# A change to a kernel

A Trainium2 kernel in Tile. Each change is traced through the code before it is run; then its result is given, and at the end why.

## The inputs

From the reference program:

~~~python
D_MODEL = 1024
BATCH = 1
SEQ = 128
DEPTH = 2
DEC_BATCH = 1
DEC_SEQ = 512
PAST_LEN = 128
GRID_W = 64
FNET_GROUPS = 4
FNET_GDIM = 64
FNET_WIDTH = FNET_GROUPS * FNET_GDIM
RET_HEADS = 6
RET_DK = 64
RET_DV = 64
HG_HEADS = 6
HG_DK = 64
HG_DV = 64
RET_WIDTH = RET_HEADS * RET_DV
HG_WIDTH = HG_HEADS * HG_DV
MIX_WIDTH = FNET_WIDTH + RET_WIDTH + HG_WIDTH
IN_SIZES = (FNET_WIDTH,
            RET_HEADS * RET_DK, RET_HEADS * RET_DK, RET_WIDTH, RET_WIDTH,
            HG_HEADS * HG_DK, HG_HEADS * HG_DK, HG_HEADS * HG_DK, HG_WIDTH, HG_WIDTH)
IN_WIDTH = sum(IN_SIZES)
D_FF = -(-(8 * D_MODEL) // (3 * 256)) * 256
CHUNK = 64
ROPE_BASE = 10000.0
LN_EPS = 1e-5
N_MOD = 6
ALPHA = (2 * DEPTH) ** 0.25
BETA = (8 * DEPTH) ** -0.25
kernel_name = "hybrid_fnet_retnet_hgrn2_diffusion_step"
_drawn_inputs = setup_inputs
def setup_inputs(seed: int = 0) -> dict:
    key = jax.random.key(seed)
    ks = jax.random.split(key, 17)
    f32 = jnp.float32
    def nrm(k, shape, s):
        return s * jax.random.normal(k, shape, f32)
    base_decay = np.log(-np.log(1.0 - 2.0 ** (-5.0 - np.arange(RET_HEADS))))
    return {
        "x_prompt": nrm(ks[0], (BATCH, SEQ, D_MODEL), 1.0),
        "x_sample": nrm(ks[1], (DEC_BATCH, DEC_SEQ, D_MODEL), 1.0),
        "c": nrm(ks[2], (DEC_BATCH, D_MODEL), 1.0),
        "state_ret": nrm(ks[3], (DEC_BATCH, DEPTH, 2, RET_HEADS, RET_DK, RET_DV), 0.5),
        "state_hgrn": nrm(ks[4], (DEC_BATCH, DEPTH, 2, HG_HEADS, HG_DK, HG_DV), 0.5),
        "c_ctx": nrm(ks[5], (D_MODEL,), 1.0),
        "w_mod": nrm(ks[6], (DEPTH, D_MODEL, N_MOD * D_MODEL), 0.5 * D_MODEL ** -0.5),
        "b_mod": nrm(ks[7], (DEPTH, N_MOD * D_MODEL), 0.02),
        "w_in": nrm(ks[8], (DEPTH, D_MODEL, IN_WIDTH), D_MODEL ** -0.5),
        "w_out": nrm(ks[9], (DEPTH, MIX_WIDTH, D_MODEL), BETA * MIX_WIDTH ** -0.5),
        "ret_log_decay": jnp.asarray(base_decay, f32) + nrm(ks[10], (DEPTH, 2, RET_HEADS), 0.05),
        "hg_lower_bound": nrm(ks[11], (2, DEPTH, HG_HEADS * HG_DK), 1.0),
        "ln_g": 1.0 + nrm(ks[12], (DEPTH, 2, D_MODEL), 0.02),
        "ln_b": nrm(ks[13], (DEPTH, 2, D_MODEL), 0.02),
        "w_gate": nrm(ks[14], (DEPTH, D_MODEL, D_FF), D_MODEL ** -0.5),
        "w_up": nrm(ks[15], (DEPTH, D_MODEL, D_FF), D_MODEL ** -0.5),
        "w_down": nrm(ks[16], (DEPTH, D_FF, D_MODEL), BETA * D_FF ** -0.5),
    }
def setup_inputs(seed=0):
    import zlib
    import numpy as np
    out = dict(_drawn_inputs(seed))
    spreads = {}
    factors = {'state_ret': 7.103, 'state_hgrn': 169.257}
    for name, (base, spread) in spreads.items():
        noise = np.random.default_rng([zlib.crc32(name.encode()), seed]).standard_normal(out[name].shape)
        drawn = base * np.exp(spread * noise) if base else spread * noise
        out[name] = __import__('jax').numpy.asarray(drawn.astype(out[name].dtype))
    for name, factor in factors.items():
        out[name] = (out[name] * factor).astype(out[name].dtype)
    return out
~~~

## The kernel

This version passes the check below. Parts that the changes do not touch are left out, as marked.

~~~python
from collections import deque
from contextlib import ExitStack
import concourse.bass as bass
import concourse.tile as tile
from concourse import mybir
from concourse._compat import with_exitstack
F32 = mybir.dt.float32
F32R = mybir.dt.float32r
BF16 = mybir.dt.bfloat16
U8 = mybir.dt.uint8
AF = mybir.ActivationFunctionType
ALU = mybir.AluOpType
L = 2
D = 1024
T = 640
NK = 8
NFF = 22
GROUPS = (((0, 4), (4, 4), (8, 4), (12, 4), (16, 6)), ((0, 6), (6, 5), (11, 5), (16, 6)))
ALPHA = float((2 * L) ** 0.25)
EPS = 1e-5
P = dict(pf=(0,), hf=0, hf4=2, vr0=1.0, vr=3.0, ew=5, lm=3, beg=12.0, dve=7.9, pace0=2.8, pace1=3.3, pace2=2.9, r=6.5, b=6.5, lev=2.4, v=6.1, hn=2.9, mixm=6.0, co=3.5, rco=4.0, rcs=3.0, norm=3.0)
HALVES = ((0, 256), (256, 384))
HH = (slice(0, 512), slice(512, 1024))
SWAP16 = [i ^ 16 for i in range(32)]
def pick(t2, p0, p1, off, dims):
    b = t2[p0:p1, 0:1]
    return bass.AP(b.tensor, b.offset + off, [list(list(b.ap)[0])] + [list(d) for d in dims])
class Slots:
    def __init__(self):
        self.rings, self.idle, self.held, self.size, self.n = {}, {}, {}, {}, 0
    def add(self, pool, kind, size, n, own=False):
        for i in range(n):
            self.rings[self.n] = (pool.ring(size, name=f"{kind}_{i}"), own)
            self.idle.setdefault(kind, deque()).append((self.n, self.n))
            self.n += 1
        self.size[kind] = size // 4
    def drop(self, *kinds):
        for kind in kinds:
            self.idle[kind] = deque(e for e in self.idle[kind] if not self.rings[e[1]][1])
    def lasting(self, kind):
        return [e for e in self.idle[kind] if not self.rings[e[1]][1]]
    def move(self, kind, to):
        e = self.lasting(kind)[0]
        self.idle[kind].remove(e)
        self.idle.setdefault(to, deque()).append(e)
        self.size[to] = self.size[kind]
    def view(self, kind, i, name, shape, dt):
        t = self.rings[i][0].tile([128, self.size[kind]], dt, name=name)
        n = 1
        for d in shape[1:]:
            n *= d
        v = t[:, 0:n]
        if len(shape) > 2:
            ax = "abcd"[:len(shape) - 1]
            v = v.rearrange(f"p ({' '.join(ax)}) -> p {' '.join(ax)}", **dict(zip(ax, shape[1:])))
        self.held[id(v)] = (kind, i, v)
        return v
    def get(self, kind, name, shape, dt=F32):
        assert self.idle[kind], f"no {kind} for {name}: {[n for n in self.names(kind)]}"
        return self.view(kind, self.idle[kind].popleft()[1], name, shape, dt)
    def names(self, kind):
        return [str(v.tensor.name) for k, i, v in self.held.values() if k == kind]
    def again(self, t, name, shape, dt=F32):
        kind, i, _ = self.held.pop(id(t))
        return self.view(kind, i, name, shape, dt)
    def rot(self, kind, name, shape, dt=F32):
        i = self.idle[kind].popleft()[1]
        self.idle[kind].append((self.n, i))
        v = self.view(kind, i, name, shape, dt)
        del self.held[id(v)]
        return v
    def free(self, *tiles):
        for t in tiles:
            kind, i, _ = self.held.pop(id(t))
            self.n += 1
            self.idle[kind].append((self.n, i))
    def oldest(self, kinds):
        return min((k for k in kinds if self.idle.get(k)), key=lambda k: self.idle[k][0])
    def can(self, **need):
        return all(sum(len(self.idle.get(c, ())) for c in (("wh", "vh") if k == "W" else (k,))) >= (n() if callable(n) else n)
                   for k, n in need.items())
class Order:
    def __init__(self):
        self.now = 0.0
        self.threads = []
    def pe(self, us):
        self.now += us
    def start(self, gen):
        self.threads.append([gen, 0.0, None])
# ... lines 90 to 103 left out
    def due(self, most=6):
        while most > 0 and self.step():
            most -= 1
    def finish(self):
        while self.threads:
            if not self.step():
                t = [th[1] for th in self.threads if th[1] > self.now]
                assert t, "threads wait for each other"
                self.now = min(t)
class Kernel:
    def __init__(self, ctx, tc, a, outs):
        self.tc, self.nc, self.a, self.outs = tc, tc.nc, a, outs
        nc = tc.nc
        PS = bass.MemoryType.PSUM
        self.const = ctx.enter_context(tc.tile_pool(name="const", bufs=1))
        self.wp = ctx.enter_context(tc.tile_pool(name="wp", bufs=1))
        self.actp = ctx.enter_context(tc.tile_pool(name="actp", bufs=1))
        self.psp = ctx.enter_context(tc.tile_pool(name="psp", bufs=8, space=PS))
        dram = ctx.enter_context(tc.tile_pool(name="dram", bufs=1, space=bass.MemoryType.DRAM))
        self.mem = Slots()
        self.get, self.free, self.can = self.mem.get, self.mem.free, self.mem.can
        self.mem.add(self.wp, "wr", 4096, 2)
        self.mem.add(self.wp, "wh", 4096, 4)
        self.mem.add(self.wp, "wl", 4096, 4)
        self.mem.add(self.actp, "ax", 4 * T, 16)
        self.mem.add(self.actp, "m4", 4096, 8)
        self.xd = dram.tile([T, D], F32, name="xd")
        self.gd = dram.tile([L, 2, 2, D], F32, name="gd")
        c = self.const
        def load(name, shape, eng=nc.gpsimd):
            t = c.tile(list(shape), F32, name=name)
            eng.dma_start(t, a[name])
            return t
        self.cvec = load("cvec", [128, NK, 2], nc.sync)
        self.ident = load("ident", [128, 128], nc.scalar)
        self.bmf = load("bmf", [128, L, 6, NK], nc.scalar)
        self.bonesr = c.tile([128, 128], F32R, name="bonesr")
        nc.gpsimd.dma_start(self.bonesr, a["bones"])
        self.bones = self.bonesr.bitcast(F32)
        self.lda = load("lda", [128, L, 2, 6])
        self.ldc = load("ldc", [128, L, 3, 2])
        self.hlb = load("hlb", [128, 2, 2, 3])
        self.mhalf = c.tile([128, 1], F32, name="mhalf")
        nc.vector.memset(self.mhalf, -0.5)
        self.epsc = c.tile([128, 1], F32, name="epsc")
        nc.vector.memset(self.epsc, EPS)
        self.jb = c.tile([128, 512], BF16, name="jb")
        self.modV = c.tile([128, L, 6, 2, NK], F32, name="modV")
    def ps(self, name):
        return self.psp.tile([128, 512], F32, tag="ps", name=name, bufs=8)
    def ax(self, name, dt=F32R):
        return self.get("ax", name, (128, T), dt)
    def hts(self, name):
        return [self.actp.tile([128, NK, T], F32R, tag=f"hT{i}", name=f"{name}{i}", bufs=1) for i in range(2)]
    def split(self, raw, hi, lo, eng=None):
        self.nc.scalar.copy(hi, raw)
        (eng or self.nc.vector).tensor_tensor(lo, raw, hi.bitcast(F32), ALU.subtract)
    def loadw(self, src, kind=None, eng=None):
        kind = kind or self.mem.oldest(("wh", "vh"))[0]
        raw = self.mem.rot("wr", "wraw", (128, 1024))
        self.nc.sync.dma_start(raw, src)
        hi, lo = self.get(kind + "h", "whi", (128, 1024), F32R), self.get(kind + "l", "wlo", (128, 1024), F32R)
        self.split(raw, hi, lo, eng)
        return hi, lo
    def mm3(self, out, lh, ll, rh, rl, first, last):
        mm = self.nc.tensor.matmul
        mm(out, lh, rh, start=first, stop=False)
        mm(out, lh, rl, start=False, stop=False)
        mm(out, ll, rh, start=False, stop=last)
    def fm_half(self, w, hT, h, name):
        ps = self.ps(name)
        c0, n = HALVES[h]
        for k in range(NK):
            ks = slice(k * 128, (k + 1) * 128)
            self.mm3(ps[:, :n], w[0][:, ks], w[1][:, ks], hT[0][:, k, c0:c0 + n], hT[1][:, k, c0:c0 + n],
                     k == 0, k == NK - 1)
        return ps
    def silu_c(self, rp):
        nc = self.nc
        cvec = self.cvec
        cs = rp.tile([128, NK, 32], F32, name="cs")
        nc.vector.memset(cs, 0.0)
        csg = rp.tile([128, NK, 2], F32, name="csg")
        nc.scalar.activation(out=csg, in_=cvec, func=AF.Sigmoid)
        nc.vector.tensor_tensor(cs[:, :, 0:2], csg, cvec, ALU.mult)
        return cs
    def modulation0_k(self, ps, cs, wm, k):
        for j in range(4):
            c0 = 512 * (k % 2) + 128 * j
            self.nc.tensor.matmul(ps[32 * j:32 * j + 32, 0:128], cs[:, k, :], wm[:, c0:c0 + 128],
                                  start=(k == 0), stop=(k == NK - 1), tile_position=(0, 32 * j))
    def modulation0_rows(self, rp, ps):
        rows = rp.tile([128, 128], F32, tag="mrows", name="mrows", bufs=2)
        self.nc.vector.tensor_copy(rows, ps[:, 0:128])
        return rows
    def modulation0(self, rows, q):
        nc = self.nc
        pt = self.ps("modpt")
        nc.tensor.transpose(pt[:, 0:128], rows, self.ident)
        ks = slice(2 * q, 2 * q + 2)
        for w in range(2):
            src = pt[:, 0:128].rearrange("p (w b s) -> p w s b", w=2, b=2)[:, w, 0:2, :]
            nc.vector.tensor_tensor(self.modV[:, 0, w, :, ks], src,
                                    self.bmf[:, 0, w, ks].unsqueeze(1).to_broadcast([128, 2, 2]), ALU.add)
        v = self.modV[:, 0, 1, :, ks]
        nc.vector.tensor_scalar(v, v, 1.0, None, ALU.add)
    def modulation(self, l, which, pace, dve):
        nc = self.nc
        keep = self.tc.keep_in_program_order
        again = self.mem.again
        yield lambda: self.can(ax=5)
        csb = [self.get("ax", "csb", (128, 512)) for _ in range(2)]
        wts = deque(self.get("ax", "wm", (128, 512)) for _ in range(3))
        acc = self.const.tile([128, 6, 2, 2, NK], F32, name="acc", tag="acc", bufs=1)
        ahead, tails = deque(), deque()
        def load(h, n, k):
            wt = again(wts.popleft(), "wm", (128, 512))
            wts.append(wt)
            r0 = (which[n] * NK + k) * 128
            keep(nc.sync.dma_start(wt, self.a["w_modT"][l, r0:r0 + 128, h * 512:(h + 1) * 512]))
            ahead.append((h, n, k, wt))
        def finish_tails(left):
            while len(tails) > left:
                t, d = tails.popleft()
                keep(nc.scalar.activation(out=t, in_=t, func=AF.Copy, accum_out=d))
        for h in range(2):
            for s in range(2):
                csb[s] = again(csb[s], "csb", (128, 512))
                nc.sync.dma_start(csb[s], self.a["crow"][s, h * 512:(h + 1) * 512].unsqueeze(0).to_broadcast([128, 512]))
                j = again(wts.popleft(), "junk", (128, 512))
                wts.append(j)
                nc.scalar.activation(out=j, in_=csb[s], func=AF.Sigmoid)
                nc.vector.tensor_tensor(csb[s], csb[s], j, ALU.mult)
                yield -pace
            pieces = deque((h, n, k) for n in range(len(which)) for k in range(NK))
            load(*pieces.popleft())
            while ahead:
                if pieces:
                    load(*pieces.popleft())
                yield -pace
                _, n, k, wt = ahead.popleft()
                d = [acc[:, n, h, s, k:k + 1] for s in range(2)]
                keep(nc.vector.scalar_tensor_tensor(self.jb, wt, 1.0, csb[0], ALU.mult, ALU.mult, accum_out=d[0]))
                if dve:
                    nc.vector.scalar_tensor_tensor(self.jb, wt, 1.0, csb[1], ALU.mult, ALU.mult, accum_out=d[1])
                else:
                    nc.gpsimd.tensor_tensor(wt, wt, csb[1], ALU.mult)
                    tails.append((wt, d[1]))
                    finish_tails(1)
            finish_tails(0)
        for n, w in enumerate(which):
            v = self.modV[:, l, w]
            nc.vector.tensor_tensor(v, acc[:, n, 0], acc[:, n, 1], ALU.add)
            nc.vector.tensor_tensor(v, v, self.bmf[:, l, w].unsqueeze(1).to_broadcast([128, 2, NK]), ALU.add)
            if w in (1, 4):
                nc.vector.tensor_scalar(v, v, 1.0, None, ALU.add)
            if w in (2, 5):
                nc.gpsimd.dma_start(self.gd[l, w // 3].rearrange("s (k f) -> f (s k)", f=128),
                                    v.rearrange("p s k -> p (s k)"))
        self.free(*csb, *wts)
        self.mark(("mod", l, which[-1]))
    def ln_rs(self, sp, st):
        nc = self.nc
        ag = sp.tile([128, 2], F32, tag="bnag", name="bnag", bufs=2)
        nc.vector.bn_aggr(ag, st)
        ve = sp.tile([128, 1], F32, tag="bnve", name="bnve", bufs=2)
        nc.gpsimd.tensor_scalar(ve, ag[:, 1:2], EPS, None, ALU.add)
        rs = sp.tile([128, 1], F32, tag="bnrs", name="bnrs", bufs=2)
        nc.gpsimd.tensor_tensor(rs, ve, self.mhalf, ALU.pow)
        return ag, rs
    def ln_scale(self, sp, st):
        ag, rs = self.ln_rs(sp, st)
        nm = sp.tile([128, 1], F32, tag="bnnm", name="bnnm", bufs=2)
        self.nc.vector.tensor_scalar(nm, ag[:, 0:1], rs, -1.0, ALU.mult, ALU.mult)
        return rs, nm
    def stats(self, sp):
        return sp.tile([128, 2, 6], F32, tag="bnst", name="bnst", bufs=4)
    def norm(self, sp, x, st):
        nc = self.nc
        rs, nm = self.ln_scale(sp, st)
        xn = sp.tile([128, D], F32, tag="y", name="xn", bufs=2)
        for h in range(2):
            nc.scalar.activation(out=xn[:, HH[h]], in_=x[:, HH[h]], func=AF.Identity, scale=rs, bias=nm)
        return xn
    def norm_T(self, sp, l, which, t, xn, hT, fast, parts=((0, 4), (4, 4))):
        nc = self.nc
        s = 1 if t == 4 else 0
        for k0, n in parts:
# ... lines 292 to 295 left out
            hf = sp.tile([128, n, 128], F32, tag="hf", name="hf", bufs=2)
# ... lines 297 to 306 left out
            (nc.vector if fast else nc.gpsimd).tensor_tensor(hT[1][:, k0:k0 + n, t * 128:(t + 1) * 128], hf,
                                                             hs.bitcast(F32), ALU.subtract)
    def unit(self, fn, needs=(), us=2.6, mem=None):
        self.units.append((fn, tuple(needs), us, mem or {}))
    def have(self, *keys):
        return all(self.at.get(k, 1e18) <= self.o.now for k in keys)
    def mark(self, key, us=0.0):
        self.at[key] = self.o.now + us
    def run_units(self, ahead=6):
        o = self.o
        while self.units:
            o.due()
            for i, (fn, needs, us, mem) in enumerate(self.units[:ahead]):
                if self.have(*needs) and self.can(**mem):
                    del self.units[i]
                    fn()
                    o.pe(us)
                    break
            else:
                if not o.step():
                    o.now += 0.25
                    assert o.now < 1e5, ("no unit gets ready", self.units[0][1:], {k: len(v) for k, v in self.mem.idle.items()})
    def tm_weights(self, l, g):
        return [self.loadw(self.a["w_tm"][l, g, j]) for j in range(2)]
    def tm_part(self, ps, t, ws, hT, half):
        for k in range(4 * half, 4 * half + 4):
            wh, wl = ws[half]
            ks = slice((k % 4) * 256, (k % 4 + 1) * 256)
            ts = slice(t * 128, (t + 1) * 128)
            self.mm3(ps[:, 0:256], hT[0][:, k, ts], hT[1][:, k, ts], wh[:, ks], wl[:, ks], k == 0, k == NK - 1)
    def tm_unit(self, l, g, t, ws, hT):
        ps = self.ps("tps")
        for half in range(2):
            self.tm_part(ps, t, ws, hT, half)
        if g == 3:
            self.mark(("V", l, g, t), P["v"])
            self.nc.scalar.copy(self.Us[:, t, :] if t < 4 else self.Up, ps[:, 0:256])
        else:
            self.tm_out(l, g, t, ps, 2)
    def tm_out(self, l, g, t, ps, n):
        self.mark(("V", l, g, t), P["v"])
        for j in range(n):
            i = 2 * g + j
            dst = (self.VH[i] if i < 3 else self.VR[i - 3])[:, t, :]
            (self.nc.scalar.copy if j % 2 else self.nc.vector.tensor_copy)(dst, ps[:, j * 128:(j + 1) * 128])
    def tm_part0(self, ps, t, w, hT, q):
        ts = slice(t * 128, (t + 1) * 128)
        for k in (2 * q, 2 * q + 1):
            ks = slice((k % 2) * 512, (k % 2 + 1) * 512)
            self.mm3(ps, hT[0][:, k, ts], hT[1][:, k, ts], w[0][:, ks], w[1][:, ks], k == 0, k == NK - 1)
    def v_tiles(self, names):
        return [self.get("ax", n, (128, 5, 128)) for n in names]
    def tm_units(self, l, g, hT, needs=()):
        ws = {}
        def one(t):
            if g not in ws:
                ws[g] = self.tm_weights(l, g)
            self.tm_unit(l, g, t, ws[g], hT)
            if t == 4:
                for w in ws[g]:
                    self.free(*w)
        for t in range(5):
            self.unit(lambda t=t: one(t), [("hT", l, t)] + list(needs), 2.6, {"W": 2} if t == 0 else None)
    def mixers(self, l, hT, mp):
        nc, a, o = self.nc, self.a, self.o
        self.mp = mp
        wa = a["w_fm"][l]
        mem = self.mem
        mem.add(mp, "m4", 4096, 4, True)
        mem.add(mp, "m3", 3072, 6, True)
        mem.add(mp, "m2", 2048, 8, True)
        self.raws, self.mix = [None] * 6, [None] * NK
        mskf = self.m4("mskf", (128, 7, 128))
        nc.sync.dma_start(mskf, a["masks"])
        self.msk = mp.tile([128, 7, 128], U8, name="msk")
        nc.vector.tensor_copy(self.msk, mskf)
        self.free(mskf)
        self.forget_bounds(l)
        self.PF, self.PK = self.m3("PF", (128, 2, 3, 128)), self.m3("PK", (128, 2, 3, 128))
        self.Pq = self.m2("Pq", (128, 3, 128))
        self.Us, self.Up = self.m4("Us", (128, 4, 256)), self.m2("Up", (128, 256))
        self.hg = {}
        if l == 0:
            o.start(self.modulation(0, (2, 3, 4), P["pace0"], True))
        w = {}
        def half(i, h, name, us):
            if h == 0:
                w[i] = self.loadw(wa[i])
            ps = self.fm_half(w[i], hT, h, name)
            if h:
                self.free(*w[i])
            return ps
        hn = [[("hT", l, 0), ("hT", l, 1)], [("hT", l, 2), ("hT", l, 3), ("hT", l, 4)]]
        def b_unit(c, i, h):
            ps = half(3 * c + i, h, f"p{i}", 0)
            if i == 0 and h == 0:
                self.hg[c] = (self.m4("F", (128, 2, 512)), self.m4("K", (128, 2, 512)), self.m2("q"))
            F, K, q = self.hg[c]
            cols = slice(h * 256, (h + 1) * 256)
            if i < 2:
                parts = [(ps[:, 0:256], F[:, 1 - i, cols], K[:, i, cols])]
                if h:
                    parts.append((ps[:, 256:384], self.PF[:, 1 - i, c, :], self.PK[:, i, c, :]))
                for src, f, k in parts:
                    nc.scalar.activation(out=f, in_=src, func=AF.Sigmoid)
                    nc.scalar.activation(out=k, in_=src, func=AF.Sigmoid, scale=-1.0)
                if h and l > 0:
                    om, lb = self.om[:, i, c:c + 1], self.lb[:, i, c:c + 1]
                    for f in (F[:, 1 - i, :], self.PF[:, 1 - i, c, :]):
# ... lines 416 to 418 left out
            else:
# ... lines 420 to 422 left out
                if h:
                    self.mark(("B", c), P["b"])
        def r_unit(c, i, h):
            ps = half(9 + 2 * c + i, h, "prq", 0)
            sc = 1.0 if i == 0 else 0.125
            if h == 0:
                if c == 0 and i == 0:
                    self.decays(l)
                    self.RP = [self.get("ax", n, (128, 5, 128)) for n in ("rqP", "rkP")]
                self.rqk[c, i] = self.m2("rx")
            x = self.rqk[c, i]
            nc.scalar.activation(out=x[:, h * 256:(h + 1) * 256], in_=ps[:, 0:256], func=AF.Copy, scale=sc)
            if h:
# ... lines 436 to 442 left out
                if i:
                    self.mark(("R", c), P["r"])
                if i and c == 2:
                    self.free(self.rope)
        def e_unit(i, h):
# ... lines 448 to 463 left out
        def add(fn, n, *args, needs=(), mem=({}, {})):
            def run(h):
                fn(*args, h)
                self.mark(("u", l, fn, *args, h))
            first = []
            if n > 1 and args != (0, 0):
                c, i = args
                first = [("u", l, fn, c, i - 1, 1) if i else ("u", l, fn, c - 1, n - 1, 1)]
            for h in range(2):
                self.unit(lambda h=h: run(h), hn[h] + list(needs) + (first if h == 0 else [("u", l, fn, *args, 0)]),
                          2.6 if h == 0 else 3.9, dict(mem[h], W=1) if h == 0 else mem[h])
# ... lines 475 to 487 left out
        def early_weights():
            for n, k in enumerate(self.korder):
                i = max(0, n - 2)
                yield lambda: ("u", l, e_unit, min(P["ew"] + i, 5), 0) in self.at and self.can(W=2 if n < 7 else 1)
                self.wo[k] = self.loadw(a["w_out"][l, k * 128:(k + 1) * 128, :])
        def more_room():
            yield lambda: self.have(("Hdone",), ("Rdone",), ("Fdone",))
            for _ in range(4):
                yield lambda: len(mem.lasting("m4")) >= 2
                mem.move("m4", "vh")
                mem.move("m4", "vl")
# ... lines 499 to 513 left out
    def m4(self, name, shape=(128, 1024), dt=F32):
        return self.get("m4", name, shape, dt)
    def m3(self, name, shape=(128, 768), dt=F32):
        return self.get("m3", name, shape, dt)
    def m2(self, name, shape=(128, 512), dt=F32):
        return self.get("m2", name, shape, dt)
    def forget_bounds(self, l):
# ... lines 521 to 523 left out
        mxv = mp.tile([128, 2, 3], F32, name="mxv")
        nc.vector.tensor_tensor(mxv, hlb[:, :, 0, :], hlb[:, :, 1, :], ALU.max)
        ex = mp.tile([128, 2, 2, 3], F32, name="ex")
# ... lines 527 to 529 left out
        sm = mp.tile([128, 2, 3], F32, name="sm")
# ... lines 531 to 534 left out
        self.lb = mp.tile([128, 2, 3], F32, name="lbv")
        nc.vector.tensor_tensor(self.lb, ex[:, :, 0, :], ex[:, :, 1, :], ALU.add)
        nc.vector.tensor_tensor(self.lb, self.lb, ex[:, :, 0, :], ALU.subtract)
        self.om = mp.tile([128, 2, 3], F32, name="om")
        nc.vector.tensor_scalar(self.om, self.lb, -1.0, 1.0, ALU.mult, ALU.add)
    def decays(self, l):
# ... lines 541 to 543 left out
        ct_ = mp.tile([128, 2], F32, name="ctab")
# ... lines 545 to 547 left out
        ea = mp.tile([128, 2, 6], F32, name="ea")
        nc.scalar.activation(out=ea, in_=self.lda[:, l], func=AF.Exp)
        nc.vector.tensor_scalar(ea, ea, -1.0, None, ALU.mult)
        ec = mp.tile([128, 3, 2], F32, name="ec")
        nc.scalar.activation(out=ec, in_=self.ldc[:, l], func=AF.Exp)
        nc.vector.tensor_scalar(ec, ec, -1.0, None, ALU.mult)
        self.gam = mp.tile([128, 3, 2], F32, name="gam")
        nc.scalar.activation(out=self.gam, in_=ec, func=AF.Exp, scale=128.0)
        self.zt = mp.tile([128, 2, 6], F32, name="zt")
# ... lines 557 to 563 left out
        DT = self.DT = self.m3("DT", (128, 6, 128))
# ... lines 565 to 598 left out
    def new_states(self, l, kind, ct):
        S = self.m4("S", (128, 2, 4, 128))
        self.nc.gpsimd.memset(S, 0.0)
        self.nc.sync.dma_start(S[:, :, 0, :], self.a["s0"][l, kind, ct])
        if kind == 0:
            self.center(S[:, :, 0, :], S[:, :, 0, :], 4)
        return S
# ... lines 606 to 632 left out
    def center(self, out, x, n):
        nc = self.nc
        m = self.mp.tile([128, 8], F32, tag="cmean", name="cmean", bufs=1)[:, 0:n]
        xv, ov = (v.rearrange("p a (h v) -> p a h v", h=2) for v in (x, out))
        m4 = m.rearrange("p (a h) -> p a h", h=2)
        nc.vector.tensor_reduce(m4, xv, axis=mybir.AxisListType.X, op=ALU.add)
        nc.vector.scalar_tensor_tensor(ov, m4.unsqueeze(3).to_broadcast([128, n // 2, 2, 64]), -1.0 / 64, xv,
                                       ALU.mult, ALU.add)
    def hgrn(self, l, ct):
# ... lines 642 to 646 left out
        if ct is None:
            bases = (self.PF, self.PK, self.Pq)
            F, K = (t.rearrange("p d c w -> p d (c w)") for t in (self.PF, self.PK))
# ... lines 650 to 654 left out
        W = nu * 128
# ... lines 656 to 659 left out
        AT = self.m4("AT", (128, 2, nu, 128))
# ... lines 661 to 664 left out
        def composite(lev):
            s = 1 << lev
            C = self.mem.again(Cs.popleft(), "C", (128, W))
            Cs.append(C)
            nc.scalar.copy(pick(C, 0, 128, 0, [[2 * s, W // s // 2], [s, 2], [1, s]]),
                           pick(Kf, 0, 128, 0, [[2 * s, W // s // 2], [W + s, 2], [1, s]]))
            return C
        C = composite(0)
# ... lines 673 to 683 left out
        S = None
        for lev in range(7):
# ... lines 686 to 700 left out
            if lev < 6:
                C = composite(lev + 1)
# ... lines 703 to 715 left out
            if lev == 4 and ct is not None:
                yield lambda: self.can(m4=1)
                S = self.new_states(l, 1, ct)
# ... lines 719 to 724 left out
        KT = self.m3("KT", (128, 2, 3, 128))
# ... lines 726 to 743 left out
    def prompt_v(self, c):
        t, i = self.RP[c // 2], 3 + c % 2
        return t[:, i:i + 1, :]
    def retention(self, l, ct):
# ... lines 748 to 767 left out
        KT = self.m3("KT", (128, 2, 3, 128))
# ... lines 769 to 776 left out
        AT = self.m4("AT", (128, 2, nu, 128))
# ... lines 778 to 784 left out
        if ct is not None:
# ... lines 786 to 791 left out
            S = self.new_states(l, 0, ct)
            V = self.VR[ct]
# ... lines 794 to 809 left out
    def head_norms(self, l, kind):
# ... lines 811 to 814 left out
        HV = ((0, 320), (320, 320))
# ... lines 816 to 843 left out
    def fourier(self, l):
        nc, a, mp = self.nc, self.a, self.mp
        yield lambda: self.have(*(("V", l, 3, t) for t in range(5))) and self.can(m4=3, m3=3, ax=2)
        U = self.Us
# ... lines 848 to 910 left out
    def feed(self, l, fp):
        nc, a, o = self.nc, self.a, self.o
        korder, wo = self.korder, self.wo
        xr = fp.tile([128, 5, D], F32, name="xr")
        for t in range(5):
            nc.sync.dma_start(xr[:, t, :], (a["x"] if l == 0 else self.xd)[t * 128:(t + 1) * 128, :])
        def pin(ins, late):
            if late:
                self.tc.keep_in_program_order(ins)
        def gates(g):
            r = []
            for s in range(2):
                gt = fp.tile([128, D], F32, tag="gate", name="gate", bufs=2)
                pin(nc.sync.dma_start(gt, self.gd[l, g, s, :].unsqueeze(0).to_broadcast([128, D])), g)
                r.append(gt)
            return r
        def lnpar(i):
            r = []
            for nm in ("ln_g", "ln_b"):
                v = fp.tile([128, D], F32, tag=nm, name=nm)
                pin(nc.sync.dma_start(v, a[nm][l, i, :].unsqueeze(0).to_broadcast([128, D])), i)
                r.append(v)
            return r
        def residual(t, h, ps, g, first, st=None):
            x, gt = xr[:, t, HH[h]], g[1 if t == 4 else 0]
            nc.vector.tensor_tensor(ps, ps, gt[:, HH[h]], ALU.mult)
            if first:
                nc.vector.scalar_tensor_tensor(x, x, ALPHA, ps, ALU.mult, ALU.add)
            else:
                nc.vector.tensor_tensor(x, x, ps, ALU.add)
            if st is not None:
                nc.vector.bn_stats(st[:, h, :], x)
        def post(t, x, st, par, key, which, hT, dst):
# ... lines 944 to 946 left out
            y = fp.tile([128, D], F32, tag="y", name="y", bufs=2)
            mu = fp.tile([128, 1], F32, tag="bnmu", name="bnmu", bufs=2)
# ... lines 949 to 952 left out
            for h in range(2):
# ... lines 954 to 956 left out
                elif fast:
                    nc.sync.dma_start(dst[:, HH[h]], x[:, HH[h]])
            if dst is not None and not (hT is None and fast):
                nc.gpsimd.dma_start(dst, x)
            if hT is None:
                return
            xn = self.norm(fp, x, st)
            begin = max(o.now, self.dve)
            self.dve = begin + P["dve"]
            def later():
                yield begin + P["beg"] - o.now
                for part in ((0, 4), (4, 4)):
                    with self.tc.high_priority(offset=2000):
                        self.norm_T(fp, key[1], which, t, xn, hT, fast, (part,))
                    o.pe(0.45)
                    if not fast and part[0] == 0:
                        yield 0.1
                self.mark(key, P["norm"])
            o.start(later())
        g1 = gates(0)
# ... lines 977 to 979 left out
        def o_unit(t, hs):
            ps = {h: self.ps("ops") for h in hs}
            ts = slice(t * 128, (t + 1) * 128)
            for n, k in enumerate(korder):
                for h in hs:
                    self.mm3(ps[h], self.mix[k][0][:, ts], self.mix[k][1][:, ts], wo[k][0][:, HH[h]], wo[k][1][:, HH[h]],
                             n == 0, n == NK - 1)
            o.pe(5.2 * len(hs))
            if t == 4:
                for k in korder:
                    self.free(*wo[k], *self.mix[k])
            with self.tc.high_priority(offset=2000):
                if 0 in hs:
                    sts[t] = self.stats(fp)
                for h in hs:
                    residual(t, h, ps[h], g1, True, sts[t])
                if 1 in hs:
                    post(t, xr[:, t, :], sts[t], par0, ("h2", l, t), 3, h2, None)
        mixed = [("mix", l, k) for k in range(NK)]
        for t in range(5):
            for hs in ((0, 1),) if t in (0, 4) else ((0,), (1,)):
                self.unit(lambda t=t, hs=hs: o_unit(t, hs), mixed if t == 0 else (), 0.0)
        self.run_units()
        g2 = []
        par1 = []
        def later_modulation():
            yield lambda: ("gu", 0, P["lm"]) in self.at
            yield from self.modulation(0, (5,), P["pace1"], False)
            yield from self.modulation(1, range(6), P["pace2"], False)
        if l == 0:
            o.start(later_modulation())
        hT = self.hts("hT") if l < L - 1 else None
        acts, wd, sgs, wgu = {}, {}, {}, {}
        hn = [[("h2", l, 0), ("h2", l, 1)], [("h2", l, 2), ("h2", l, 3), ("h2", l, 4)]]
        def gu_unit(f, h):
            if f not in wgu:
                wgu[f] = (self.loadw(a["w_gate"][l, f]), self.loadw(a["w_up"][l, f], eng=nc.gpsimd if f in P["pf"] else None))
                sgs[f] = fp.tile([128, T], F32, tag="sg", name="sg", bufs=1)
            c0, n = HALVES[h]
            pg = self.fm_half(wgu[f][0], h2, h, "pg")
            pu = self.fm_half(wgu[f][1], h2, h, "pu")
            self.mark(("gu", l, f))
            sg = sgs[f][:, c0:c0 + n]
            nc.scalar.activation(out=sg, in_=pg[:, :n], func=AF.Sigmoid)
            nc.vector.tensor_tensor(sg, sg, pg[:, :n], ALU.mult)
            nc.vector.tensor_tensor(sg, sg, pu[:, :n], ALU.mult)
            if h:
                for w in wgu.pop(f):
                    self.free(*w)
                acts[f] = (self.ax("ah"), self.ax("al"))
                self.split(sgs[f], *acts[f])
                wd[f] = self.loadw(a["w_down"][l, f * 128:(f + 1) * 128, :])
        def d_unit(gi, t, hs):
            f0, n = GROUPS[l][gi]
            if not g2:
                g2.extend(gates(1))
                par1.extend(lnpar(1))
            ps = {h: self.ps("dps") for h in hs}
            ts = slice(t * 128, (t + 1) * 128)
            for f in range(f0, f0 + n):
                for h in hs:
                    self.mm3(ps[h], acts[f][0][:, ts], acts[f][1][:, ts], wd[f][0][:, HH[h]], wd[f][1][:, HH[h]],
                             f == f0, f == f0 + n - 1)
            o.pe(0.65 * n * len(hs))
            if t == 4 and 1 in hs:
                for f in range(f0, f0 + n):
                    self.free(*wd.pop(f), *acts.pop(f))
            final = gi == len(GROUPS[l]) - 1
            with self.tc.high_priority(offset=2000 if final else 0):
                if final and 0 in hs:
                    sts[t] = self.stats(fp)
                for h in hs:
                    residual(t, h, ps[h], g2, gi == 0, sts[t] if final else None)
                if final and 1 in hs:
                    last(t, xr[:, t, :], sts[t])
        def last(t, x, st):
            if l < L - 1:
                post(t, x, st, par1, ("hT", l + 1, t), 0, hT, self.xd[t * 128:(t + 1) * 128, :])
            else:
                post(t, x, st, par1, None, 0, None,
                     self.outs["ys"][t * 128:(t + 1) * 128, :] if t < 4 else self.outs["yp"])
        for gi, (f0, n) in enumerate(GROUPS[l]):
            for f in range(f0, f0 + n):
                for h in range(2):
                    self.unit(lambda f=f, h=h: gu_unit(f, h), hn[h] + ([("gu", l, f)] if h else []), 5.2 if h == 0 else 7.8,
                              {"W": 2} if h == 0 else {"ax": 2})
            if gi < len(GROUPS[l]) - 1:
                for t in range(5):
                    self.unit(lambda gi=gi, t=t: d_unit(gi, t, (0, 1)), [("mod", 0, 5)] if l == 0 else (), 0.0)
                self.run_units(ahead=4 if gi == 0 else 1)
        self.run_units(ahead=1)
        gi = len(GROUPS[l]) - 1
        if l < L - 1:
            self.VH, self.VR = self.v_tiles(("VH0", "VH1", "VH2")), self.v_tiles(("VR0",))
        for t in range(5):
            for hs in ((0, 1),) if t == 0 else ((0,), (1,)):
                self.unit(lambda t=t, hs=hs: d_unit(gi, t, hs), (), 0.0)
        if l < L - 1:
            ws, left = {}, {0: 5, 1: 5}
            def tm2(g, t):
                if g not in ws:
                    ws[g] = self.tm_weights(l + 1, g)
                    self.mark(("tm2", g))
                self.tm_unit(l + 1, g, t, ws[g], hT)
                left[g] -= 1
                if not left[g]:
                    for w in ws[g]:
                        self.free(*w)
            for g in range(2):
                for t in range(5):
                    self.unit(lambda g=g, t=t: tm2(g, t), [("hT", l + 1, t)] + ([("tm2", g)] if t else []),
                              2.6, {"W": 2} if t == 0 else None)
        self.run_units(ahead=10)
        o.finish()
        for kind in ("vh", "vl"):
# ... lines 1095 to 1098 left out
def trunk(ctx: ExitStack, tc: tile.TileContext, a, outs):
    ctx.enter_context(tc.manual_schedule(engines={mybir.EngineType.PE}))
    K = Kernel(ctx, tc, a, outs)
    nc = tc.nc
    K.o, K.units, K.at, K.dve, K.kv = Order(), [], {}, 0.0, nc.gpsimd
    hT = K.hts("hT")
    with tc.tile_pool(name="ini", bufs=1) as ip:
        K.VH, K.VR = K.v_tiles(("VH0", "VH1", "VH2")), K.v_tiles(("VR0",))
        cs = K.silu_c(ip)
        for kind in ("vh", "vh", "vl", "vl"):
            K.mem.move("m4", kind)
        xts, wms, ws = [], [], []
        wmem = deque(K.get("m4", "wm", (128, 1024)) for _ in range(4))
        def load_x(*ts):
            for t in ts:
                xt = ip.tile([128, D], F32, tag="x0", name="x0", bufs=5)
                nc.sync.dma_start(xt, a["x"][t * 128:(t + 1) * 128, :])
                xts.append(xt)
        load_x(*range(5))
        for q in range(4):
            for kp in range(4):
                if kp % 2:
                    w = K.mem.again(wmem.popleft(), "wm", (128, 1024)) if q > 1 else wmem.popleft()
                    wmem.append(w)
                else:
                    w = ip.tile([128, 1024], F32, tag="wm", name="wm", bufs=4)
                nc.sync.dma_start(w, a["w_mod0"][q, kp])
                wms.append(w)
            ws.append(K.loadw(a["w_tm0"][q], "wwvv"[q]))
        for t in range(5):
            st = K.stats(ip)
# ... lines 1130 to 1135 left out
        def weights(q, *ks):
            if mps[q] is None:
                mps[q] = K.ps("modps")
            for k in ks:
                K.modulation0_k(mps[q], cs, wms[4 * q + k // 2], k)
        def norm(t, q):
            K.norm_T(ip, 0, 0, t, xts[t], hT, t % 2 == 0, ((2 * q, 2),))
        def part(t, q):
            if q == 0:
                pss[t] = K.ps("tps")
            K.tm_part0(pss[t], t, ws[q], hT, q)
            if q == 3:
                K.tm_out(0, 0, t, pss[t], 4)
                K.mark(("V", 0, 1, t), P["v"])
# ... lines 1150 to 1172 left out
    for l in range(L):
        K.VR += K.v_tiles(("VR1", "VR2"))
        with tc.tile_pool(name=f"M{l}", bufs=1) as mp:
            K.mixers(l, hT, mp)
        with tc.tile_pool(name=f"F{l}", bufs=1) as fp:
            hT = K.feed(l, fp)
def _tables():
    import numpy as np
    f = np.float32
    def r12(v):
        v = np.ascontiguousarray(v, f)
        b = v.view(np.uint32)
        b = (b + np.uint32(0x7FF) + ((b >> np.uint32(12)) & np.uint32(1))) & np.uint32(0xFFFFF000)
        return b.view(f)
    t = {}
    t["ident"] = np.eye(128, dtype=f)
    t["bones"] = np.kron(np.eye(2), np.full((64, 64), 1.0 / 64)).astype(f)
    i = np.arange(128)
    rel = i[None, :] - i[:, None]
    t["rtab"] = np.stack([np.maximum(rel, 0), np.maximum(-rel, 0), np.tile(i + 1, (128, 1)), np.tile(128 - i, (128, 1))],
                         1).astype(f)
    t["ctab"] = np.stack([127 - i, i], 1).astype(f)
    m = []
    for lev in range(7):
        b = i >> lev
        m.append((b[:, None] != b[None, :]) & ((b >> 1)[:, None] == (b >> 1)[None, :]))
    t["masks"] = np.stack(m, 1).astype(f)
    inv = np.power(f(10000.0), -np.arange(0, 32, 2, dtype=f) / f(32)).astype(f)
# ... lines 1201 to 1206 left out
    def two_parts(v):
        v = v.astype(f)
        h = r12(v)
        return np.stack([h, v - h])
    dft = np.zeros((2, 2, 128, 2, 512), f)
    tt, kk = np.arange(256), np.arange(256)
    for par in range(2):
        w = 2 * np.pi * ((tt[:, None] * (2 * kk + par)[None, :]) % 512) / 512
        m = np.concatenate([np.cos(w), np.sin(w)], 1) / np.sqrt(512.0)
        dft[par] = two_parts(m.reshape(2, 128, 512).transpose(1, 0, 2))
    t["dft"] = dft
    w = 2 * np.pi * ((i[:, None] * i[None, :]) % 128) / 128
    t["dftp"] = (np.concatenate([np.cos(w), np.sin(w)], 1) / np.sqrt(128.0)).astype(f)
    n = np.arange(64)
    w = 2 * np.pi * ((n[:, None] * n[None, :]) % 64) / 64
    c64 = np.stack([np.kron(np.eye(2), np.cos(w) / 8), np.kron(np.eye(2), -np.sin(w) / 8)], 1).astype(f)
    t["c64"] = c64
    t["c64r"] = np.ascontiguousarray(two_parts(c64).transpose(1, 0, 2, 3))
    return t
def _arrange(x_prompt, x_sample, c, state_ret, state_hgrn, c_ctx, w_mod, b_mod, w_in, w_out,
             ret_log_decay, hg_lower_bound, ln_g, ln_b, w_gate, w_up, w_down):
    import numpy as np
    def n(v):
        return np.asarray(v)
    r = dict(_tables())
    r["x"] = np.concatenate([n(x_sample)[0], n(x_prompt)[0]], 0)
    r["cvec"] = np.stack([n(c)[0], n(c_ctx)], -1).reshape(8, 128, 2).transpose(1, 0, 2)
    r["crow"] = np.stack([n(c)[0], n(c_ctx)])
    r["w_mod0"] = n(w_mod)[0, :, :2 * D].reshape(4, 2, 128, 2, 4, 256).transpose(4, 0, 2, 1, 3, 5).reshape(4, 4, 128, 1024)
    r["w_modT"] = n(w_mod).transpose(0, 2, 1)
    r["bmf"] = n(b_mod).reshape(L, 6, NK, 128).transpose(3, 0, 1, 2)
    w = n(w_in).reshape(L, 8, 128, 3712)
    o_uf, o_rq, o_rk, o_rv, o_rg, o_hq, o_ff, o_fb, o_hi, o_hg = (
        0, 256, 640, 1024, 1408, 1792, 2176, 2560, 2944, 3328)
    tiles = []
    for ct in range(3):
        tiles += [o_ff + 128 * ct, o_fb + 128 * ct, o_hq + 128 * ct]
    for ct in range(3):
        tiles += [o_rq + 128 * ct, o_rk + 128 * ct]
    tiles += [o_hg + 128 * ct for ct in range(3)] + [o_rg + 128 * ct for ct in range(3)]
    r["w_fm"] = np.stack([w[:, :, :, o:o + 128].transpose(0, 2, 1, 3).reshape(L, 128, 1024) for o in tiles], 1)
    tm = np.concatenate([w[..., o_hi:o_hi + 384], w[..., o_rv:o_rv + 384], w[..., 0:256]], -1)
    r["w_tm"] = tm.reshape(L, 2, 4, 128, 4, 256).transpose(0, 4, 1, 3, 2, 5).reshape(L, 4, 2, 128, 1024)
    r["w_tm0"] = tm[0, :, :, :512].reshape(4, 2, 128, 512).transpose(0, 2, 1, 3).reshape(4, 128, 1024)
    r["w_out"] = n(w_out)
    for k, v in (("w_gate", w_gate), ("w_up", w_up)):
        r[k] = n(v).reshape(L, 8, 128, NFF, 128).transpose(0, 3, 2, 1, 4).reshape(L, NFF, 128, 1024)
    r["w_down"] = n(w_down)
    ld = n(ret_log_decay)
    r["lda"] = np.broadcast_to(ld[None], (128, L, 2, 6))
    r["ldc"] = np.repeat(ld.reshape(L, 2, 3, 2).transpose(3, 0, 2, 1), 64, axis=0)
    r["hlb"] = n(hg_lower_bound).reshape(2, L, 3, 128).transpose(3, 0, 1, 2)
    r["ln_g"], r["ln_b"] = n(ln_g), n(ln_b)
    s0 = np.zeros((L, 2, 3, 128, 2, 128), np.float32)
    for i, st in enumerate((n(state_ret)[0], n(state_hgrn)[0])):
        v = st.reshape(L, 2, 3, 2, 64, 64)
        for hh in range(2):
            s0[:, i, :, 64 * hh:64 * hh + 64, :, 64 * hh:64 * hh + 64] = v[:, :, :, hh].transpose(0, 2, 3, 1, 4)
    r["s0"] = s0
    return {k: np.ascontiguousarray(v) for k, v in r.items()}
_OUTS = {"yp": (128, D), "ys": (512, D), "sr": (L, 2, 6, 64, 64), "sh": (L, 2, 6, 64, 64)}
def kernel(**inputs):
    import concourse.bacc as _bacc
    import numpy as _np
    from concourse.bass_utils import run_bass_kernel_spmd as _run
    nc = _bacc.Bacc("TRN2", target_bir_lowering=False, num_devices=1)
    arrays, args, outs = {}, {}, {}
    for k, v in _arrange(**inputs).items():
        arrays[f"in_{k}"] = v
        args[k] = nc.dram_tensor(f"in_{k}", v.shape, mybir.dt.from_np(v.dtype), kind="ExternalInput").ap()
    for k, s in _OUTS.items():
        outs[k] = nc.dram_tensor(f"out_{k}", s, F32, kind="ExternalOutput").ap()
# ... lines 1279 to 1281 left out
    shapes = {"yp": (1, 128, D), "ys": (1, 512, D), "sr": (1, L, 2, 6, 64, 64), "sh": (1, L, 2, 6, 64, 64)}
    return tuple(_np.asarray(r[f"out_{k}"]).reshape(shapes[k]) for k in ("yp", "ys", "sr", "sh"))
~~~

## The check

Each version is built for the chip and then run in the instruction-level simulator with its race detector on. The run must end, and the outputs must be finite and agree with the reference within bounds. A version can fail by a data race, a semaphore race, a deadlock, NaN or inf, wrong values, a read of memory that it has not written, or a refusal by the build. The simulator fills memory that was never written with NaN and refuses most reads of bytes that still belong to an earlier tile. Tile gives a tile its slot at its first write; tiles of one tag take their slots in the order in which the code first writes them, while other ready work may be reordered; a deadlock over slots is found when the kernel is built.

## Change 1, to the kernel above

~~~diff
--- before.py
+++ after.py
@@ -18,7 +18,7 @@
 GROUPS = (((0, 4), (4, 4), (8, 4), (12, 4), (16, 6)), ((0, 6), (6, 5), (11, 5), (16, 6)))
 ALPHA = float((2 * L) ** 0.25)
 EPS = 1e-5
-P = dict(pf=(0,), hf=0, hf4=2, vr0=1.0, vr=3.0, ew=5, lm=3, beg=12.0, dve=7.9, pace0=2.8, pace1=3.3, pace2=2.9, r=6.5, b=6.5, lev=2.4, v=6.1, hn=2.9, mixm=6.0, co=3.5, rco=4.0, rcs=3.0, norm=3.0)
+P = dict(pf=(0,), hf=0, hf4=2, vr0=1.0, vr=3.0, ew=5, lm=3, beg=12.0, dve=7.9, pace0=3.4, pace2=3.6, r=6.5, b=6.5, lev=2.4, v=6.1, hn=2.9, mixm=6.0, co=3.5, rco=4.0, rcs=3.0, norm=3.0)
 HALVES = ((0, 256), (256, 384))
 HH = (slice(0, 512), slice(512, 1024))
 SWAP16 = [i ^ 16 for i in range(32)]
@@ -181,7 +181,7 @@
     def silu_c(self, rp):
         nc = self.nc
         cvec = self.cvec
-        cs = rp.tile([128, NK, 32], F32, name="cs")
+        cs = self.cs = self.const.tile([128, NK, 32], F32, name="cs")
         nc.vector.memset(cs, 0.0)
         csg = rp.tile([128, NK, 2], F32, name="csg")
         nc.scalar.activation(out=csg, in_=cvec, func=AF.Sigmoid)
@@ -207,6 +207,51 @@
                                     self.bmf[:, 0, w, ks].unsqueeze(1).to_broadcast([128, 2, 2]), ALU.add)
         v = self.modV[:, 0, 1, :, ks]
         nc.vector.tensor_scalar(v, v, 1.0, None, ALU.add)
+    def modulation_pe(self, l, which, pace):
+        nc = self.nc
+        keep = self.tc.keep_in_program_order
+        again = self.mem.again
+        yield lambda: self.can(ax=5)
+        slots = deque(self.get("ax", "wm", (128, 512)) for _ in range(5))
+        pieces = deque((w, h, k) for w in which for h in range(2) for k in range(NK))
+        ahead = deque()
+        def load():
+            w, h, k = pieces.popleft()
+            wt = again(slots.popleft(), "wm", (128, 512))
+            slots.append(wt)
+            keep(nc.sync.dma_start(wt, self.a["w_modn"][2 * (w - 2) + h, k]))
+            ahead.append((w, h, k, wt))
+        for _ in range(4):
+            load()
+        while ahead:
+            yield -pace
+            w, h, k, wt = ahead.popleft()
+            if k == 0:
+                ps = self.ps("modps")
+            for j in range(4):
+                nc.tensor.matmul(ps[32 * j:32 * j + 32, 0:128], self.cs[:, k, :], wt[:, 128 * j:128 * j + 128],
+                                 start=(k == 0), stop=(k == NK - 1), tile_position=(0, 32 * j))
+            self.o.pe(0.3)
+            if pieces:
+                load()
+            if k < NK - 1:
+                continue
+            rows = self.const.tile([128, 128], F32, tag="mrows", name="mrows", bufs=2)
+            nc.vector.tensor_copy(rows, ps[:, 0:128])
+            yield -1.5
+            pt = self.ps("modpt")
+            nc.tensor.transpose(pt[:, 0:128], rows, self.ident)
+            self.o.pe(0.11)
+            v = self.modV[:, l, w, :, 4 * h:4 * h + 4]
+            nc.vector.tensor_tensor(v, pt[:, 0:128].rearrange("p (j s) -> p s j", j=4)[:, 0:2, :],
+                                    self.bmf[:, l, w, 4 * h:4 * h + 4].unsqueeze(1).to_broadcast([128, 2, 4]), ALU.add)
+            if w in (1, 4):
+                nc.vector.tensor_scalar(v, v, 1.0, None, ALU.add)
+            if w in (2, 5) and h:
+                nc.gpsimd.dma_start(self.gd[l, w // 3].rearrange("s (k f) -> f (s k)", f=128),
+                                    self.modV[:, l, w].rearrange("p s k -> p (s k)"))
+        self.free(*slots)
+        self.mark(("mod", l, which[-1]))
     def modulation(self, l, which, pace, dve):
         nc = self.nc
         keep = self.tc.keep_in_program_order
@@ -220,7 +265,7 @@
             wt = again(wts.popleft(), "wm", (128, 512))
             wts.append(wt)
             r0 = (which[n] * NK + k) * 128
-            keep(nc.sync.dma_start(wt, self.a["w_modT"][l, r0:r0 + 128, h * 512:(h + 1) * 512]))
+            keep(nc.sync.dma_start(wt, self.a["w_modT"][r0:r0 + 128, h * 512:(h + 1) * 512]))
             ahead.append((h, n, k, wt))
         def finish_tails(left):
             while len(tails) > left:
@@ -387,7 +432,7 @@
         self.Us, self.Up = self.m4("Us", (128, 4, 256)), self.m2("Up", (128, 256))
         self.hg = {}
         if l == 0:
-            o.start(self.modulation(0, (2, 3, 4), P["pace0"], True))
+            o.start(self.modulation_pe(0, (2, 3, 4, 5), P["pace0"]))
         w = {}
         def half(i, h, name, us):
             if h == 0:
@@ -1004,10 +1049,8 @@
         par1 = []
         def later_modulation():
             yield lambda: ("gu", 0, P["lm"]) in self.at
-            yield from self.modulation(0, (5,), P["pace1"], False)
-            yield from self.modulation(1, range(6), P["pace2"], False)
-        if l == 0:
-            o.start(later_modulation())
+            yield from self.modulation(1, range(5) if l == 0 else (5,), P["pace2"], False)
+        o.start(later_modulation())
         hT = self.hts("hT") if l < L - 1 else None
         acts, wd, sgs, wgu = {}, {}, {}, {}
         hn = [[("h2", l, 0), ("h2", l, 1)], [("h2", l, 2), ("h2", l, 3), ("h2", l, 4)]]
@@ -1065,7 +1108,7 @@
                               {"W": 2} if h == 0 else {"ax": 2})
             if gi < len(GROUPS[l]) - 1:
                 for t in range(5):
-                    self.unit(lambda gi=gi, t=t: d_unit(gi, t, (0, 1)), [("mod", 0, 5)] if l == 0 else (), 0.0)
+                    self.unit(lambda gi=gi, t=t: d_unit(gi, t, (0, 1)), [("mod", l, 5)], 0.0)
                 self.run_units(ahead=4 if gi == 0 else 1)
         self.run_units(ahead=1)
         gi = len(GROUPS[l]) - 1
@@ -1233,7 +1276,8 @@
     r["cvec"] = np.stack([n(c)[0], n(c_ctx)], -1).reshape(8, 128, 2).transpose(1, 0, 2)
     r["crow"] = np.stack([n(c)[0], n(c_ctx)])
     r["w_mod0"] = n(w_mod)[0, :, :2 * D].reshape(4, 2, 128, 2, 4, 256).transpose(4, 0, 2, 1, 3, 5).reshape(4, 4, 128, 1024)
-    r["w_modT"] = n(w_mod).transpose(0, 2, 1)
+    r["w_modn"] = n(w_mod)[0, :, 2 * D:].reshape(NK, 128, NK, 512).transpose(2, 0, 1, 3)
+    r["w_modT"] = n(w_mod)[1].T
     r["bmf"] = n(b_mod).reshape(L, 6, NK, 128).transpose(3, 0, 1, 2)
     w = n(w_in).reshape(L, 8, 128, 3712)
     o_uf, o_rq, o_rk, o_rv, o_rg, o_hq, o_ff, o_fb, o_hi, o_hg = (
~~~

### Trace

1. The diff in its order.
 - `P`: `pace0` becomes 3.4, `pace1` goes, `pace2` becomes 3.6. Emission times only.
 - `silu_c`: `cs` moves from pool `ini` to `self.const`, [128, 8, 32] F32, and is kept as `self.cs`.
 - New `modulation_pe`: five `ax` slots, PSUM tiles `modps` and `modpt` under tag `ps`, a new `const` tag `mrows` with `bufs=2`, writes of `modV` and `gd`.
 - `modulation`: `w_modT` loses its layer index.
 - `mixers`: starts `modulation_pe(0, (2, 3, 4, 5), ...)`.
 - `feed`: `later_modulation` runs in both layers, planes 0–4 of layer 1 in l = 0 and plane 5 in l = 1; `d_unit` needs `("mod", l, 5)`.
 - `_arrange`: new `w_modn`; `w_modT` is layer 1 only.

2. `pace1`: its only printed reader was `self.modulation(0, (5,), P["pace1"], False)`, which the diff deletes. No printed KeyError remains.

3. `w_modn` indices. `n(w_mod)[0, :, 2 * D:]` is (1024, 4096); the reshape gives (k, p, m, col) = (8, 128, 8, 512) and the transpose (m, k, p, col). Index `2 * (w - 2) + h` is 0 for w=2, h=0; 3 for w=3, h=1; 7 for w=5, h=1. Each `[m, k]` is [128, 512], the shape of `wt`. In bounds.

4. Matmul. For k=0, j=0..3 the stationary `self.cs[:, k, :]` is [128, 32] and the moving slice [128, 128]; output goes to partitions 32j..32j+31 at `tile_position=(0, 32 * j)`. The output quadrant fits the column tile. Does one `start` clear another group's bits? The Trainium skill's page on PSUM puts the cleared zone at the bank times the quadrants written, so the four j groups are separate. k=0 starts, k=1..6 accumulate, k=7 stops. `self.cs` is written by the memset and the multiply in `silu_c`, before the mixers.

5. Layout of the result. After the transpose the columns are 32j+s. `"p (j s) -> p s j"` with `[:, 0:2, :]` gives [128, 2, 4], matching `modV[:, l, w, :, 4 * h:4 * h + 4]`. Feature 512h+128j+f is chunk 4h+j, the same slice as in `bmf`. Planes w=4 get their plus 1. One PSUM operand enters each vector add. `gd` is written at h=1, after both halves are set in program order. Values agree.

6. Slots in `modulation_pe`. Four loads fill slots 0–3. Trip 0 multiplies piece 0 and then loads piece 4 into slot 4; trip 1 loads piece 5 into slot 0, whose matmuls were issued in trip 0. At trip 59 piece 63 is loaded; trips 60–63 only drain `ahead`. `again` makes a new tile each time, so Tile orders reuse behind the readers.

7. PSUM: can `modps`, held about 24 units of time over eight trips, starve the bank pool? It takes one of eight buffers, and `modpt` comes after `rows` is copied. The start-up code similarly holds `tps` tiles over four q steps while `modps` and `modpt` tiles come and go. One held bank leaves seven for units that evacuate their own tiles. The bodies of the other mixer threads are partly left out, so the exact peak cannot be counted, but no printed cycle appears.

8. `ax` slots in the mixers: 3 VH, 3 VR and 5 here leave 5, and `RP` takes 2. Other takers are behind `can` where printed. `retention` and `head_norms` are left out.

9. Layer 1's feed. The first yield is true at once, since `("gu", 0, 3)` was marked in layer 0. Could `acts` take 12 of 16 slots first and starve `can(ax=5)`? The thread is started after the output units freed `self.mix`, and `o.due()` runs before the units are chosen, so it should take five before the first gate unit's second half. Then 11 remain: five f values use 10, and f=5's second half waits for the 16 pieces, about 60 units of time. `run_units` advances `now` by 0.25 meanwhile. It ends, subject to the left-out `step`.

10. Layer 0's later part: 80 pieces at 3.6 are 288, against 16·3.3 + 96·2.9 = 331 before. `modV[1, 0..1]` is set no later than before. The final f of a six-wide group cannot get its two slots until the five are freed, so four remain for `v_tiles`. `w_modT` as `n(w_mod)[1].T` is (6144, 1024); the largest row start is (40+7)·128 = 6016. Good.

11. Space, since two tiles become lasting. Per partition, in bytes: `wp` 10·4096 = 40960. `actp`: `ax` 16·2560 = 40960, `m4` 8·4096 = 32768, `hT0` and `hT1` 2·20480 = 40960. Sum 155648.
 `const` before: `cvec` 64, `ident` 512, `bmf` 384, `bones` 512, `lda` 96, `ldc` 48, `hlb` 48, `mhalf` and `epsc` 8, `jb` 1024, `modV` 768, `acc` 768 = 4232, without padding.

12. Pool `F{l}`: `xr` 20480, `gate` 8192, `ln_g` and `ln_b` 8192, `y` 8192, `sg` 2560, `hf` 2·2048 = 4096: 51712. Statistics: `bnst` 4·48 = 192, `bnag` 16, `bnve`, `bnrs`, `bnnm`, `bnmu` 8 each: 240. With steps above: 155648 + 4232 + 51712 + 240 = 211832 before the change.
 The Trainium skill's page on SBUF gives 224 KiB active less 16 KiB of descriptor scratch, about 208 KiB = 212992. Slack before: at most 1160.

13. Growth: `cs` is 8·32·4 = 1024 and `mrows` 2·512 = 1024, both in `const`, open through every pool. Does anything leave `const`? `acc` and `jb` are still used by `modulation`; nothing is removed. What `ini` gives back does not help M or F, which open after it closes. New F total: 213880, which is 888 above 212992, before padding and before any unseen tile.

14. Pool `M{l}` as a cross-check: own `m4` 16384, `m3` 18432, `m2` 16384, `msk` 896 = 52096. With 155648 and 4232 that is 211976 before the printed small tables; slack is at most 1016, less than 2048. After the change it is at least 214024, over by 1032. Two phases that both filled the passing version to within about 1 KiB of 208 KiB suggest that this is the limit the sizes were fitted to.

15. Weighing. Arithmetic, indices, slots and order close on the printed lines. The space sum does not: both long phases exceed the stated usable size. The remaining doubt is whether the scratch reserve is exactly 16 KiB in this build. If it is, the refusal comes at build time, ahead of any run. The forecast is a refusal for lack of SBUF; should the reserve be smaller, the riskiest access is the held `modps` bank.

Verdict before the run: the build refuses it (chance of passing: 24 in 100).

### Result

The version was refused by the build.

~~~text
ValueError: Not enough space for pool "M0" with 51.125 kb per partition, max_allocated=0 in MemoryType.SB. There was 49.625 kb per partition left
  Pool allocated at kernel.py:1218
  line 1324, in kernel: trunk(tc, args, outs)
~~~

## Trying a fix

Steps 11 to 14 found it. Pool "M0" asks for 51.125 kb and finds 49.625, a shortage of 1.5. Step 13's 2048 lasting bytes, `cs` and `mrows` in `self.const`, cause it. A repair can return both: one of the five `ax` slots can hold them, covering every later pool.

~~~diff
--- before.py
+++ after.py
@@ -179,10 +179,8 @@
                      k == 0, k == NK - 1)
         return ps
-    def silu_c(self, rp):
+    def silu_c(self, cs, csg):
         nc = self.nc
         cvec = self.cvec
-        cs = self.cs = self.const.tile([128, NK, 32], F32, name="cs")
         nc.vector.memset(cs, 0.0)
-        csg = rp.tile([128, NK, 2], F32, name="csg")
         nc.scalar.activation(out=csg, in_=cvec, func=AF.Sigmoid)
         nc.vector.tensor_tensor(cs[:, :, 0:2], csg, cvec, ALU.mult)
@@ -213,5 +211,8 @@
         again = self.mem.again
         yield lambda: self.can(ax=5)
-        slots = deque(self.get("ax", "wm", (128, 512)) for _ in range(5))
+        aux = self.get("ax", "mcs", (128, T))
+        cs = self.silu_c(aux[:, 0:256].rearrange("p (k s) -> p k s", k=NK),
+                         aux[:, 512:528].rearrange("p (k s) -> p k s", k=NK))
+        slots = deque(self.get("ax", "wm", (128, 512)) for _ in range(4))
         pieces = deque((w, h, k) for w in which for h in range(2) for k in range(NK))
         ahead = deque()
@@ -222,5 +223,5 @@
             keep(nc.sync.dma_start(wt, self.a["w_modn"][2 * (w - 2) + h, k]))
             ahead.append((w, h, k, wt))
-        for _ in range(4):
+        for _ in range(3):
             load()
         while ahead:
@@ -230,5 +231,5 @@
                 ps = self.ps("modps")
             for j in range(4):
-                nc.tensor.matmul(ps[32 * j:32 * j + 32, 0:128], self.cs[:, k, :], wt[:, 128 * j:128 * j + 128],
+                nc.tensor.matmul(ps[32 * j:32 * j + 32, 0:128], cs[:, k, :], wt[:, 128 * j:128 * j + 128],
                                  start=(k == 0), stop=(k == NK - 1), tile_position=(0, 32 * j))
             self.o.pe(0.3)
@@ -237,5 +238,5 @@
             if k < NK - 1:
                 continue
-            rows = self.const.tile([128, 128], F32, tag="mrows", name="mrows", bufs=2)
+            rows = aux[:, 256 + 128 * h:384 + 128 * h]
             nc.vector.tensor_copy(rows, ps[:, 0:128])
             yield -1.5
@@ -251,5 +252,5 @@
                 nc.gpsimd.dma_start(self.gd[l, w // 3].rearrange("s (k f) -> f (s k)", f=128),
                                     self.modV[:, l, w].rearrange("p s k -> p (s k)"))
-        self.free(*slots)
+        self.free(aux, *slots)
         self.mark(("mod", l, which[-1]))
     def modulation(self, l, which, pace, dve):
@@ -1148,5 +1149,5 @@
     with tc.tile_pool(name="ini", bufs=1) as ip:
         K.VH, K.VR = K.v_tiles(("VH0", "VH1", "VH2")), K.v_tiles(("VR0",))
-        cs = K.silu_c(ip)
+        cs = K.silu_c(ip.tile([128, NK, 32], F32, name="cs"), ip.tile([128, NK, 2], F32, name="csg"))
         for kind in ("vh", "vh", "vl", "vl"):
             K.mem.move("m4", kind)
~~~

`const` shrinks by 2048 bytes, so M0 should find 51.625 kb for its 51.125. The held slot has 640 words: 256 for `cs`, 256 for two `rows`, 16 for `csg`. The count stays at five `ax` slots, with three loads ahead and reuse still one trip behind the reader. The main remaining risk is emission order: `modV` planes 3 and 4 are now written by `modulation_pe` and left-out lines read them, and a hidden fault there could be a read of unwritten memory. Chance of passing: 74 in 100.

The patched version passed the check.

The run confirms that the build accepts the layout and that the outputs pass; it was not run on a chip. The patch cures the fault: `const` is back to its former size, and the PE modulation stays. It gives up one of four loads ahead and computes the `cs` values a second time. The feared order of `modV` planes 3 and 4 brought no read of unwritten memory, though that fear was a guess at left-out lines. No other printed place needs the same mending.

## Why change 1 failed

All pools that are open together must fit in a partition, and the build enforces it. The Trainium skill's SBUF page gives about 208 KiB usable. In the passing kernel `cs` sat in pool `ini`, which closes before the mixers' pool opens, and `modulation_pe` with its `mrows` tiles did not exist, so neither counted in a long phase.

On a chip. The build refuses this version, so no program exists and nothing reaches a chip.

The trace in hindsight. Steps 11 to 14 decided it: 2048 bytes of lasting growth against a slack of at most 1160 bytes for `F{l}` and 1016 for `M{l}`. Recounted, 155648, 4232, 51712, 240 and 52096 hold. Step 14's excess of 1032 bytes was a lower bound, stated before the small tables and padding.

The result settles step 15's doubt about the reserve: the limit does refuse this layout, and `M0` is met first. Whether `F0` would also be refused was not run. The refused build left open the point of step 7 that rested on left-out lines (the bodies of the other mixer threads). The patched version keeps one `modps` tile held over eight trips and five `ax` slots in `modulation_pe`, and it passed, so neither stopped the build or the run there.

To carry over. When a change moves a tile from a pool that closes early into one that stays open, or adds a tile under a new tag there, add its bytes per partition times `bufs` to the sum of each later phase and compare with the usable SBUF per partition.
